# A change to a kernel

A Trainium2 kernel in Tile for eight cores. Each change is traced through the code before it is run; then its result is given, and at the end why.

## The inputs

From the reference program:

~~~python
D_MODEL = 1024
BATCH = 1
SEQ = 2048
DEPTH = 1
HEAD_DIM = 64
FOX_HEADS = 8
DIFF_HEADS = 4
FOX_WIDTH = FOX_HEADS * HEAD_DIM
DIFF_WIDTH = DIFF_HEADS * 2 * HEAD_DIM
MIX_WIDTH = FOX_WIDTH + DIFF_WIDTH
IN_WIDTH = 3 * FOX_WIDTH + FOX_HEADS + 3 * DIFF_WIDTH
D_FF = ((8 * D_MODEL // 3 + 255) // 256) * 256
BLOCK_Q = 128
EPS = 1e-6
kernel_name = "fox_diffattn_hybrid_adaln"
_drawn_inputs = setup_float32
def setup_float32(seed: int = 0) -> dict:
    key = jax.random.key(0)
    ks = jax.random.split(key, 20)
    f32 = jnp.float32
    nrm = lambda k, shape, s: jax.random.normal(k, shape, f32) * s
    d = D_MODEL
    return {
        "x": nrm(ks[0], (BATCH, SEQ, d), 1.0),
        "c": nrm(ks[1], (BATCH, d), 1.0),
        "ln1_g": 1.0 + nrm(ks[2], (DEPTH, d), 0.02),
        "ln2_g": 1.0 + nrm(ks[3], (DEPTH, d), 0.02),
        "w_ada": nrm(ks[4], (DEPTH, d, 6 * d), 0.5 * d ** -0.5),
        "b_ada": nrm(ks[5], (DEPTH, 6 * d), 0.02),
        "w_in": nrm(ks[6], (DEPTH, d, IN_WIDTH), d ** -0.5),
        "b_f": 1.5 + nrm(ks[7], (DEPTH, FOX_HEADS), 0.1),
        "fox_qk_g": 1.0 + nrm(ks[8], (DEPTH, 2, HEAD_DIM), 0.02),
        "diff_qk_g": 1.0 + nrm(ks[9], (DEPTH, 2, HEAD_DIM), 0.02),
        "diff_lam": nrm(ks[10], (DEPTH, 4, HEAD_DIM), 0.1),
        "diff_norm_g": 1.0 + nrm(ks[11], (DEPTH, 2 * HEAD_DIM), 0.02),
        "w_out": nrm(ks[12], (DEPTH, MIX_WIDTH, d), MIX_WIDTH ** -0.5),
        "w_gate": nrm(ks[13], (DEPTH, d, D_FF), d ** -0.5),
        "w_up": nrm(ks[14], (DEPTH, d, D_FF), d ** -0.5),
        "w_down": nrm(ks[15], (DEPTH, D_FF, d), D_FF ** -0.5),
    }
def setup_float32(seed=0):
    import zlib
    import numpy as np
    out = dict(_drawn_inputs(seed))
    spreads = {}
    factors = {'ln1_g': 8.0,
     'ln2_g': 8.0,
     'b_f': 8.0,
     'fox_qk_g': 8.0,
     'diff_qk_g': 8.0,
     'diff_lam': 3.723,
     'diff_norm_g': 26.131}
    for name, (base, spread) in spreads.items():
        noise = np.random.default_rng([zlib.crc32(name.encode()), seed]).standard_normal(out[name].shape)
        drawn = base * np.exp(spread * noise) if base else spread * noise
        out[name] = __import__('jax').numpy.asarray(drawn.astype(out[name].dtype))
    for name, factor in factors.items():
        out[name] = (out[name] * factor).astype(out[name].dtype)
    return out
def setup_inputs():
    return {k: jnp.asarray(v).astype(jnp.bfloat16) for k, v in setup_float32(0).items()}
~~~

## The kernel

This version passes the check below. Lines that stand in the diff are not repeated here, as marked.

~~~python
import numpy as np
import concourse.bass as bass
import concourse.tile as tile
from concourse import mybir
AF = mybir.ActivationFunctionType
ALU = mybir.AluOpType
AX = mybir.AxisListType
BF = mybir.dt.bfloat16
FH = mybir.dt.float16
F32 = mybir.dt.float32
PSUM = bass.MemoryType.PSUM
ALL = [list(range(8))]
D = 1024
S = 2048
NF = 22
EPS = 1e-6
# ... lines 17 to 28 stand in the diff
    for r in range(8):
        for t in range(16):
            tab[r, :, t] = slopes[r] / SC * (128 * t + pidx)
        tab[r, :, 16] = 1.0 if r % 2 == 0 else 0.0
        tab[r, :, 17] = 0.0 if r % 2 == 0 else 1.0
    tabd = nc.inline_tensor(tab, name="percore")
    cst = np.zeros((128, 4, 128), np.float32)
    cst[:, 0] = np.eye(128)
    cst[:, 1] = pidx[:, None] <= pidx[None, :]
    cst[:, 2] = np.where(pidx[:, None] <= pidx[None, :], 0.0, NEG)
    cst[:, 3] = np.where(pidx[None, :] <= pidx[:, None], 0.0, NEG)
    cstd = nc.inline_tensor(cst, name="consts")
    with (
        tc.tile_pool(name="perm", bufs=1) as perm,
        tc.tile_pool(name="psum", bufs=1, space=PSUM) as pp,
        tc.tile_pool(name="dram", bufs=1, space=bass.MemoryType.DRAM) as dram,
    ):
        csf = perm.tile([128, 2, 128], F32, name="csf")
        idf = csf[:, 0, :]
        trif = csf[:, 1, :]
        idb = perm.tile([128, 128], BF, name="idb")
# ... lines 50 to 62 stand in the diff
        g1b = perm.tile([128, D], BF, name="g1b")
        g2b = perm.tile([128, D], BF, name="g2b")
        mod48 = perm.tile([128, 48], F32, name="mod48")
# ... lines 66 to 125 stand in the diff
        for g in range(2):
            nc.sync.dma_start(
                xown[:, g, :],
                xv[g][:, bass.ds(pid, 1), :, :].rearrange("a s p d -> a (s p) d"),
            )
        nc.sync.dma_start(wout[:], ins["w_out"][0].rearrange("(k p) n -> p k n", p=128))
        gsrc = ins["w_gate"][0].rearrange("(k p) n -> p k n", p=128)
        for k in range(8):
            nc.sync.dma_start(gate[:, k, :], gsrc[:, k, :])
        xT = {}
        def xtrans(t):
            c, q = divmod(t, 4)
            if q == 0:
                xT[c] = early.tile([128, 8, 512], BF, name=f"xT{c}", tag=f"xT{c}")
            ps = pp.tile([128, 8, 128], BF, name="psx", tag=("s1", "s2")[t % 2], bufs=2)
            for k in range(8):
                nc.tensor.transpose(ps[:, k, :], xn[t][:, 128 * k:128 * k + 128], idb[:])
            if t % 3 == 2:
# ... lines 144 to 153 stand in the diff
        nc.vector.reciprocal(small[:, 8:16], small[:, 0:8])
# ... lines 155 to 194 stand in the diff
        for k in range(8):
            nc.tensor.matmul(psbias[:], shb[:, k, :], wraw[:, k, :], start=(k == 0), stop=(k == 7))
        bbc = early.tile([128, 449], F32, name="bbc")
        nc.vector.tensor_copy(bbc[:], psbias[:])
        nc.vector.tensor_tensor(bbc[:, 256:257], bbc[:, 256:257], bfb[:], ALU.add)
        psg = pp.tile([64, 4], BF, name="psg", tag="tp")
        nc.tensor.transpose(psg[:], gqt[:], idb[0:4, 0:4])
        gk = perm.tile([97, 2], F32, name="gk")
        gt4 = perm.tile([64, 4], F32, name="gt4")
        nc.vector.tensor_copy(gt4[:], psg[:])
        nc.vector.memset(gk[:], 1.0)
        for i in range(2):
            nc.vector.scalar_tensor_tensor(gk[0:64, i:i + 1], gt4[:, 2 * i:2 * i + 1], 0.125,
                                           gt4[:, 2 * i + 1:2 * i + 2], ALU.mult, ALU.mult)
        lprod = early.tile([128, 2, 64], F32, name="lprod")
        lsum = early.tile([128, 2], F32, name="lsum")
        sj = perm.tile([128, 1], F32, name="sj")
        lv = lamb[:].rearrange("p (a b) f -> p a b f", b=2)
        nc.vector.tensor_tensor(lprod[:], lv[:, :, 0, :], lv[:, :, 1, :], ALU.mult)
        nc.vector.tensor_reduce(lsum[:], lprod[:], axis=AX.X, op=ALU.add)
        nc.scalar.activation(lsum[:], lsum[:], AF.Exp)
# ... lines 216 to 236 stand in the diff
            nc.gpsimd.memset(stg[i][:, :, 0, 64:66], SC)
            nc.gpsimd.memset(stg[i][:, :, 2, 64:65], SC)
            nc.gpsimd.memset(stg[i][:, :, 1, 96:97], SC)
            nc.gpsimd.memset(stg[i][:, :, 3, 96:97], SC)
            nc.gpsimd.memset(mst[i][:], 0.0)
        Q, K = [], []
        for c in range(4):
            Q.append([att.tile([97, 512], FH, name=f"Q{m}{c}") for m in range(2)])
            K.append([att.tile([97, 512], FH, name=f"K{m}{c}") for m in range(2)])
        carry = att.tile([128, 4], F32, name="carry")
# ... lines 247 to 269 stand in the diff
            nc.scalar.activation(az[:], az[:], AF.Ln, bias=1.0)
            nc.vector.scalar_tensor_tensor(lf[:], zf, 0.0, az[:], ALU.min, ALU.subtract)
            pscum = pp.tile([128, 4], F32, name="pscum", tag="tp")
            nc.tensor.matmul(pscum[:], trif, lf[:], start=True, stop=False)
            for q in range(3):
# ... lines 275 to 288 stand in the diff
                for q in range(4):
                    nc.tensor.transpose(ps[:, 128 * q:128 * q + 128], st[:, q, i, 0:97], idh[:])
                if dst is Q:
                    nc.vector.tensor_copy(dst[c][m][0:96, :], ps[0:96, :])
                else:
                    nc.scalar.activation(dst[c][m][:], ps[:], AF.Copy, scale=gk[:, m:m + 1])
                yield 512
        def pass1(c):
            pm = att.tile([128, 2, 4, 4], F32, name="pm", tag="pm", bufs=2)
            for m in range(2):
                for q in range(4):
                    for kc in range(c + 1):
                        n = 512 if kc < c else 128 * (q + 1)
                        ps = pp.tile([128, 512], F32, name="ps1", tag="s1", bufs=2)
                        nc.tensor.matmul(ps[:, 0:n], Q[c][m][0:66, 128 * q:128 * q + 128], K[kc][m][0:66, 0:n], start=True, stop=True)
                        if kc < c:
                            nc.vector.tensor_reduce(pm[:, m, q, kc:kc + 1], ps[:], axis=AX.X, op=ALU.max)
                        else:
                            jk = att.tile([128, 512], BF, name="jk", tag="jk", bufs=1)
                            nc.vector.tensor_tensor_reduce(jk[:, 0:n], ps[:, 0:n], cmask[:, 512 - n:512], 1.0, NEG, ALU.add, ALU.max, pm[:, m, q, kc:kc + 1])
                        yield n
            mx = att.tile([128, 2, 4], F32, name="mx", tag="mx", bufs=2)
            nc.vector.tensor_reduce(mx[:], pm[:, :, :, 0:c + 1], axis=AX.X, op=ALU.max)
            ms = mst[c % 2]
            for m, col in ((0, 96), (1, 32)):
                nc.vector.tensor_scalar(ms[:, :, col], mx[:, m, :], -1.0 / SC, None, ALU.mult)
            ps = pp.tile([128, 512], FH, name="psmx", tag="tp")
            for q in range(4):
                nc.tensor.transpose(ps[:, 128 * q:128 * q + 128], ms[:, q, :], idh[:])
            nc.vector.tensor_copy(Q[c][0][96:97, :], ps[96:97, :])
            nc.scalar.copy(Q[c][1][96:97, :], ps[32:33, :])
            yield 512
        def pass2(c):
            po = [pp.tile([128, 512], F32, name=f"po{i}", tag=f"po{i}") for i in range(2)]
            fox = [po[1][:, 129 + 65 * q:129 + 65 * q + 65] for q in range(4)]
            dif = [po[0][:, 129 * q:129 * q + 129] for q in range(3)] + [po[1][:, 0:129]]
            started = [False, False]
            nk = 4 * c + 4
            for m in (0, 1):
                for kt in range(nk):
                    q0 = max(0, kt - 4 * c)
                    n = 512 - 128 * q0
                    ps = pp.tile([128, 512], F32, name="ps2", tag="s2", bufs=2)
                    kc, ki = divmod(kt, 4)
                    nc.tensor.matmul(ps[:, 0:n], K[kc][m][:, 128 * ki:128 * ki + 128], Q[c][m][:, 128 * q0:512], start=True, stop=(kt < 4 * c))
                    if kt >= 4 * c:
                        nc.tensor.matmul(ps[:, 0:128], idb[:], maskT[:], start=False, stop=True)
                    pt = att.tile([128, 512], BF, name="pt", tag="pt", bufs=4)
                    nc.scalar.activation(pt[:, 0:n], ps[:, 0:n], AF.Exp)
                    for q in range(q0, 4):
                        if m == 0:
                            o, b, rhs = fox[q], 1, V[:, kt, 0:65]
                        else:
                            o, b, rhs = dif[q], (0 if q < 3 else 1), V[:, kt, 65:194]
                        nc.tensor.matmul(o, pt[:, 128 * (q - q0):128 * (q - q0) + 128], rhs, start=not started[b],
                                         stop=(kt == 4 * c + q), skip_group_check=True)
                        started[b] = True
                    yield n + (n // 128) * (65 if m == 0 else 129)
            at = att.tile([128, 4, 192], BF, name="at", tag="at", bufs=2)
            ri = att.tile([128, 8], F32, name="ri", tag="ri", bufs=2)
            fx = po[1][:, 129:389].rearrange("p (q e) -> p q e", e=65)
            d3 = po[0][:, 0:387].rearrange("p (q e) -> p q e", e=129)
            nc.vector.reciprocal(ri[:, 0:4], fx[:, :, 0])
            nc.vector.reciprocal(ri[:, 4:7], d3[:, :, 128])
            nc.vector.reciprocal(ri[:, 7:8], po[1][:, 128:129])
            nc.vector.tensor_scalar(ri[:, 4:8], ri[:, 4:8], sj[:], None, ALU.mult)
            nc.vector.tensor_tensor(at[:, :, 0:64], fx[:, :, 1:65], ri[:, 0:4].unsqueeze(2).to_broadcast([128, 4, 64]), ALU.mult)
            nc.vector.tensor_tensor(at[:, 0:3, 64:192], d3[:, :, 0:128], ri[:, 4:7].unsqueeze(2).to_broadcast([128, 3, 128]), ALU.mult)
            nc.vector.tensor_scalar(at[:, 3, 64:192], po[1][:, 0:128], ri[:, 7:8], None, ALU.mult)
            rv = recv[c // 2][64 * (c % 2):64 * (c % 2) + 64, :, :]
            with tc.collective(replica_groups=ALL, shared_outs=[rv], sems=1) as cc:
                inc = cc.remote_dma_broadcast_einops(rv, at[:], remote_sem=cc.sems[0], rearrange="R (S pl) q c -> S (q pl) R c")
                cc.wait_inc(cc.sems[0], inc, acquire=[rv])
            yield 0
        tot_in = 4 * 8 * 449 + 4 * 512
        def tot1(c):
            return 8 * 512 * c + 2 * 1280 + 512
        def tot2(c):
            return (8 * c) * 512 + 2 * 1280 + (16 * c + 10) * 194
        def merge(*streams):
            live = [[0, tot, g] for g, tot in streams]
            while live:
                s = min(live, key=lambda e: e[0] / e[1])
                try:
# ... lines 373 to 382 stand in the diff
        up = late.tile([128, 8, 2816], BF, name="up")
# ... lines 384 to 395 stand in the diff
            rstd_of(s4[:], s4[:], 128)
            dn = late.tile([128, 4, 128], BF, name="dn", tag="dn", bufs=1)
            nc.vector.tensor_tensor(dn[:], dsum[:], s4[:].unsqueeze(2).to_broadcast([128, 4, 128]), ALU.mult)
            ps = pp.tile([128, 8, 128], BF, name="psmt", tag="tp")
            fo = late.tile([128, 4, 128], BF, name="fo", tag="fo", bufs=1)
            nc.gpsimd.tensor_copy(fo[:].rearrange("p a (j c) -> p a j c", j=2), rv[:, :, :, 0:64])
            for k in range(4):
                nc.tensor.transpose(ps[:, k, :], fo[:, k, :], idb[:])
            for k in range(4):
                nc.tensor.transpose(ps[:, 4 + k, :], dn[:, k, :], idb[:])
            mixT = late.tile([128, 8, 128], BF, name="mixT", tag="mh", bufs=1)
# ... lines 407 to 413 stand in the diff
                nc.vector.tensor_tensor(x2[:, g, hs], po[:], g1b[:, hs], ALU.mult)
                nc.vector.tensor_tensor(x2[:, g, hs], x2[:, g, hs], xown[:, g, hs], ALU.add)
            s1 = late.tile([128, 1], F32, name="s1", tag="s1t", bufs=2)
            hn = late.tile([128, D], BF, name="hn", tag="mh", bufs=1)
            nc.scalar.activation(hn[:], x2[:, g, :], AF.Square, accum_out=s1[:])
            rstd_of(s1[:], s1[:], D)
            nc.scalar.activation(hn[:], x2[:, g, :], AF.Copy, scale=s1[:])
            ps = pp.tile([128, 8, 128], BF, name="psht", tag="tp")
            for k in range(8):
                nc.tensor.transpose(ps[:, k, :], hn[:, 128 * k:128 * k + 128], idb[:])
            ht = late.tile([128, 8, 128], BF, name=f"h2T{g}")
# ... lines 425 to 433 stand in the diff
        down = late2.tile([128, NF, D], BF, name="down")
# ... lines 435 to 468 stand in the diff
        late2p.__exit__(None, None, None)
        latep.__exit__(None, None, None)
~~~

## The check

Each version is built for the chip and then run in the instruction-level simulator with its race detector on. The run must end, and the outputs must be finite and agree with the reference within bounds. A version can fail by a data race, a semaphore race, a deadlock, NaN or inf, wrong values, a read of memory that it has not written, or a refusal by the build. The simulator fills memory that was never written with NaN and refuses most reads of bytes that still belong to an earlier tile. Tile gives a tile its slot at its first write; tiles of one tag take their slots in the order in which the code first writes them, while other ready work may be reordered; a deadlock over slots is found when the kernel is built.

## Change 1, to the kernel above

~~~diff
--- before.py
+++ after.py
@@ -17,12 +17,11 @@
 SC = 64.0
 NEG = -1.0e30
 def input_shard_spec():
-    return {"w_ada": (None, None, ("core_a", "core_b", "hbm"))}
+    return {}
 def kernel(tc, ins, outs):
     nc = tc.nc
     out = outs[0]
     pid = nc.sync.partition_id()
-    pidg = nc.gpsimd.partition_id()
     slopes = np.array([2.0 ** (-2.0 * (r // 2 + 1)) for r in range(8)])
     pidx = np.arange(128)
     tab = np.zeros((8, 128, 18), np.float32)
@@ -50,13 +49,11 @@
         idh = perm.tile([128, 128], FH, name="idh")
         onesf = perm.tile([128, 128], F32, name="onesf")
         onesb = perm.tile([128, 128], BF, name="onesb")
-        cmask = perm.tile([128, 512], BF, name="cmask")
-        maskT = perm.tile([128, 128], BF, name="maskT")
         pc = perm.tile([128, 18], F32, name="pc")
         nc.vector.memset(onesf[:], 1.0)
         nc.vector.memset(onesb[:], 1.0)
         gate = perm.tile([128, 8, 2816], BF, name="gate")
-        wout = perm.tile([128, 8, D], BF, name="wout")
+        wout = perm.tile([128, 8, D], BF, name="wout", tag="wo")
         recv = [perm.tile([128, 8, 192], BF, name=f"recv{g}") for g in range(2)]
         xown = perm.tile([128, 2, D], BF, name="xown")
         x2 = perm.tile([128, 2, D], F32, name="x2")
@@ -66,60 +63,65 @@
         r16 = perm.tile([128, 16], F32, name="r16")
         a1 = perm.tile([128, 8], F32, name="a1")
         a2 = perm.tile([128, 8], F32, name="a2")
-        vecT = perm.tile([128, 73], F32, name="vecT")
+        vecT = perm.tile([128, 65], F32, name="vecT")
         small = perm.tile([128, 64], F32, name="small")
-        modrow = perm.tile([8, 128], F32, name="modrow")
-        modrecv = perm.tile([8, 8, 128], F32, name="modrecv")
+        modrow = perm.tile([4, 128], F32, name="modrow")
+        modrow2 = perm.tile([4, 128], F32, name="modrow2")
         gdn = perm.tile([128, 1], F32, name="gdn")
-        epsc = perm.tile([128, 1], F32, name="epsc")
-        nc.vector.memset(epsc[:], EPS)
         def rstd_of(dst, ssq, n):
-            nc.scalar.activation(dst, ssq, AF.Ln, bias=epsc[:], scale=1.0 / n)
-            nc.scalar.activation(dst, dst, AF.Exp, scale=-0.5)
+            nc.gpsimd.tensor_scalar(dst, ssq, 1.0 / n, EPS, ALU.mult, ALU.add)
+            nc.gpsimd.tensor_scalar(dst, dst, -0.5, None, ALU.pow)
         nc.scalar.preload_act_table_set("natural_log_exp_and_others")
         attp = tc.tile_pool(name="attp", bufs=1)
         att = attp.__enter__()
         earlyp = tc.tile_pool(name="early", bufs=1, side="right")
         early = earlyp.__enter__()
+        x0 = ins["x"][0]
+        vecc = early.tile([8, 128], BF, name="vecc")
         vec = early.tile([128, 128], BF, name="vec")
-        nc.sync.dma_start(csf[:], cstd[:, 0:2, :])
-        nc.sync.dma_start(vec[0:8, :], ins["c"][0].rearrange("(a b) -> a b", b=128))
-        nc.sync.dma_start(vec[8:16, :], ins["ln1_g"][0].rearrange("(a b) -> a b", b=128))
-        nc.sync.dma_start(vec[16:24, :], ins["ln2_g"][0].rearrange("(a b) -> a b", b=128))
-        nc.sync.dma_start(vec[24:72, :], ins["b_ada"][0].rearrange("(a b) -> a b", b=128))
-        nc.sync.dma_start(vec[72:73, :], ins["diff_norm_g"][0].unsqueeze(0))
+        modrecv = early.tile([4, 8, 128], F32, name="modrecv")
+        modrecv2 = att.tile([4, 8, 128], F32, name="modrecv2")
+        cmask = att.tile([128, 512], BF, name="cmask")
+        maskT = att.tile([128, 128], BF, name="maskT")
+        nc.scalar.dma_start(csf[:], cstd[:, 0:2, :])
+        nc.scalar.dma_start(vecc[:], ins["c"][0].rearrange("(a b) -> a b", b=128))
+        wada = early.tile([128, 8, 256], BF, name="wada", tag="xT2")
+        wsrc = ins["w_ada"][0].rearrange("(k p) n -> p k n", p=128)
+        nc.sync.dma_start(wada[:], wsrc[:, :, bass.ds(pid * 256, 256)])
         xst = early.tile([128, 2, D], BF, name="xst", tag="xT1")
-        x0 = ins["x"][0]
         nc.sync.dma_start(xst[:], x0[bass.ds(pid * 256, 256), :].rearrange("(q p) d -> p q d", p=128))
-        wada = [early.tile([128, 4, 768], BF, name=f"wada{i}", tag=f"xT{2 + i}") for i in range(2)]
-        wsrc = ins["w_ada"][0].rearrange("(k p) n -> p k n", p=128)
-        for k in range(0, 8, 2):
-            nc.sync.dma_start(wada[k // 4][:, k % 4:k % 4 + 2, :], wsrc[:, k:k + 2, :])
+        nc.scalar.dma_start(vec[0:8, :], ins["ln1_g"][0].rearrange("(a b) -> a b", b=128))
+        nc.scalar.dma_start(vec[16:64, :], ins["b_ada"][0].rearrange("(a b) -> a b", b=128))
+        nc.scalar.dma_start(vec[8:16, :], ins["ln2_g"][0].rearrange("(a b) -> a b", b=128))
+        nc.scalar.dma_start(vec[64:65, :], ins["diff_norm_g"][0].unsqueeze(0))
         xn = []
         def loadx(t):
             xt = early.tile([128, D], BF, name=f"xn{t}", tag="xn", bufs=5)
             nc.sync.dma_start(xt[:], x0[128 * t:128 * t + 128, :])
             xn.append(xt)
-        for t in range(4):
-            loadx(t)
         wraw = early.tile([128, 8, 449], BF, name="wraw")
         w0 = ins["w_in"][0].rearrange("(k p) n -> p k n", p=128)
         for dst, n, off in ((0, 64, pid * 64), (64, 64, pid * 64 + 512), (128, 64, pid * 64 + 1544),
                             (192, 64, pid * 64 + 2056), (256, 1, pid + 1536), (257, 64, pid * 64 + 1024),
                             (321, 128, (pid // 2) * 128 + 2568)):
             nc.sync.dma_start(wraw[:, :, dst:dst + n], w0[:, :, bass.ds(off, n)], allow_slow_non_contiguous=True)
-        nc.sync.dma_start(pc[:], tabd[bass.ds(pid, 1), :, :].rearrange("a p c -> (a p) c"))
+        for t in range(4):
+            loadx(t)
         bfb = early.tile([128, 1], BF, name="bfb")
         nc.sync.dma_start(bfb[:], ins["b_f"][:, bass.ds(pid, 1)].to_broadcast([128, 1]), allow_slow_non_contiguous=True)
+        nc.sync.dma_start(pc[:], tabd[bass.ds(pid, 1), :, :].rearrange("a p c -> (a p) c"))
         gqt = early.tile([4, 64], BF, name="gqt")
         nc.sync.dma_start(gqt[0:2, :], ins["fox_qk_g"][0])
         nc.sync.dma_start(gqt[2:4, :], ins["diff_qk_g"][0])
-        for t in range(4, 16):
-            loadx(t)
         lamb = early.tile([128, 4, 64], BF, name="lamb")
         nc.sync.dma_start(lamb[:], ins["diff_lam"][:].to_broadcast([128, 4, 64]))
         csl = early.tile([128, 2, 128], F32, name="csl")
         nc.sync.dma_start(csl[:], cstd[:, 2:4, :])
+        wadb = early.tile([128, 8, 512], BF, name="wadb", tag="xT3")
+        for t in range(4, 16):
+            loadx(t)
+            if t == 7:
+                nc.sync.dma_start(wadb[:], wsrc[:, :, bass.ds(pid * 512 + 2048, 512)])
         nc.vector.tensor_copy(idb[:], idf)
         nc.vector.tensor_copy(idh[:], idf)
         xv = x0.rearrange("(g a s p) d -> g a s p d", g=2, a=8, s=8)
@@ -144,10 +146,10 @@
                 nc.scalar.copy(xT[c][:, :, 128 * q:128 * q + 128], ps[:])
             else:
                 nc.vector.tensor_copy(xT[c][:, :, 128 * q:128 * q + 128], ps[:])
-        psv = pp.tile([128, 80], BF, name="psv", tag="tp")
-        nc.tensor.transpose(psv[:, 0:73], vec[0:73, :], idb[0:73, 0:73])
-        nc.vector.tensor_copy(vecT[:], psv[:, 0:73])
-        cT = vecT[:, 0:8]
+        psc = pp.tile([128, 8], BF, name="psc", tag="tp")
+        nc.tensor.transpose(psc[:], vecc[:], idb[0:8, 0:8])
+        cT = small[:, 24:32]
+        nc.vector.tensor_copy(cT, psc[:])
         nc.vector.tensor_scalar(small[:, 0:8], cT, -1.0, 80.0, ALU.mult, ALU.min)
         nc.scalar.activation(small[:, 0:8], small[:, 0:8], AF.Exp)
         nc.vector.tensor_scalar(small[:, 0:8], small[:, 0:8], 1.0, None, ALU.add)
@@ -155,40 +157,38 @@
         condh = perm.tile([128, 8], FH, name="condh")
         nc.vector.tensor_tensor(condh[:], cT, small[:, 8:16], ALU.mult)
         psm = pp.tile([128, 8], F32, name="psm", tag="u")
-        for j in range(6):
+        for j in range(2):
             for k in range(8):
-                nc.tensor.matmul(psm[:, j:j + 1], wada[k // 4][:, k % 4, 128 * j:128 * j + 128], condh[:, k:k + 1],
+                nc.tensor.matmul(psm[:, j:j + 1], wada[:, k, 128 * j:128 * j + 128], condh[:, k:k + 1],
                                  start=(k == 0), stop=(k == 7))
-        junk = early.tile([128, D], BF, name="junk")
+        junk = early.tile([128, 2, D], BF, name="junk", tag="wp")
         ss = small[:, 16:18]
-        for q in range(2):
-            nc.scalar.activation(junk[:], xst[:, q, :], AF.Square, accum_out=ss[:, q:q + 1])
-        pay = perm.tile([128, 8], F32, name="pay")
-        rstd_of(pay[:, 6:8], ss, D)
-        nc.vector.tensor_copy(pay[:, 0:6], psm[:, 0:6])
-        psr = pp.tile([8, 128], F32, name="psr", tag="tp")
+        nc.vector.tensor_tensor_reduce(junk[:, 0, :], xst[:, 0, :], xst[:, 0, :], 1.0, 0.0, ALU.mult, ALU.add, ss[:, 0:1])
+        nc.scalar.activation(junk[:, 1, :], xst[:, 1, :], AF.Square, accum_out=ss[:, 1:2])
+        pay = perm.tile([128, 4], F32, name="pay")
+        rstd_of(pay[:, 2:4], ss, D)
+        nc.vector.tensor_copy(pay[:, 0:2], psm[:, 0:2])
+        psr = pp.tile([4, 128], F32, name="psr", tag="tp")
         nc.tensor.transpose(psr[:], pay[:], idf)
         nc.vector.tensor_copy(modrow[:], psr[:])
         with tc.collective(replica_groups=ALL, shared_outs=[modrecv[:]], sems=1) as cc:
             inc = cc.remote_dma_broadcast_einops(modrecv[:], modrow[:], remote_sem=cc.sems[0], repeat="R p f -> S p R f")
             cc.wait_inc(cc.sems[0], inc, acquire=[modrecv[:]])
-        for t in range(16):
+        psv = pp.tile([128, 80], BF, name="psv", tag="tp")
+        nc.tensor.transpose(psv[:, 0:65], vec[0:65, :], idb[0:65, 0:65])
+        nc.vector.tensor_copy(vecT[:], psv[:, 0:65])
+        for t in range(4):
             xtrans(t)
-        psb = pp.tile([128, 8, 8], F32, name="psb", tag="tp")
+        psb = pp.tile([128, 8, 4], F32, name="psb", tag="tp")
         for r in range(8):
-            nc.tensor.transpose(psb[:, r, :], modrecv[:, r, :], csf[0:8, 0, 0:8])
-        nc.vector.tensor_tensor(mod48[:].rearrange("p (r j) -> p r j", j=6), psb[:, :, 0:6],
-                                vecT[:, 24:72].rearrange("p (r j) -> p r j", j=6), ALU.add)
-        nc.vector.tensor_copy(r16[:].rearrange("p (r j) -> p r j", j=2), psb[:, :, 6:8])
-        nc.vector.scalar_tensor_tensor(a1[:], mod48[:, 8:16], 1.0, vecT[:, 8:16], ALU.add, ALU.mult)
-        nc.vector.scalar_tensor_tensor(a2[:], mod48[:, 32:40], 1.0, vecT[:, 16:24], ALU.add, ALU.mult)
-        nc.vector.tensor_scalar(gdn[:], vecT[:, 72:73], 0.8, None, ALU.mult)
-        wp = early.tile([128, 8, 449], FH, name="wp")
+            nc.tensor.transpose(psb[:, r, :], modrecv[:, r, :], csf[0:4, 0, 0:4])
+        nc.vector.tensor_tensor(mod48[:, 0:16].rearrange("p (r j) -> p r j", j=2), psb[:, :, 0:2],
+                                vecT[:, 16:32].rearrange("p (r j) -> p r j", j=2), ALU.add)
+        nc.vector.tensor_copy(r16[:].rearrange("p (r j) -> p r j", j=2), psb[:, :, 2:4])
+        nc.vector.scalar_tensor_tensor(a1[:], mod48[:, 8:16], 1.0, vecT[:, 0:8], ALU.add, ALU.mult)
+        wp = early.tile([128, 8, 449], FH, name="wp", tag="wp")
         for k in range(8):
-            if k % 2 == 0:
-                nc.vector.tensor_scalar(wp[:, k, :], wraw[:, k, :], a1[:, k:k + 1], None, ALU.mult)
-            else:
-                nc.scalar.activation(wp[:, k, :], wraw[:, k, :], AF.Copy, scale=a1[:, k:k + 1])
+            nc.vector.tensor_scalar(wp[:, k, :], wraw[:, k, :], a1[:, k:k + 1], None, ALU.mult)
         shb = early.tile([128, 8, 128], FH, name="shb")
         nc.vector.tensor_copy(shb[:], mod48[:, 0:8].unsqueeze(2).to_broadcast([128, 8, 128]))
         psbias = pp.tile([128, 449], F32, name="psbias", tag="u")
@@ -216,21 +216,13 @@
         nc.vector.tensor_tensor(sj[:], lsum[:, 1:2], lsum[:, 0:1], ALU.subtract)
         nc.vector.tensor_scalar(sj[:], sj[:], -0.2, None, ALU.add)
         nc.vector.scalar_tensor_tensor(sj[:], sj[:], pc[:, 17:18], pc[:, 16:17], ALU.mult, ALU.add)
-        for dst, base in ((g1b, 16), (g2b, 40)):
-            for h in range(2):
-                dg = early.tile([128, 4, 128], BF, name="dg", tag="dg", bufs=2)
-                psd = pp.tile([128, 512], F32, name="psd", tag="s1", bufs=2)
-                for i in range(4):
-                    nc.vector.tensor_scalar(dg[:, i, :], idb[:], mod48[:, base + 4 * h + i:base + 4 * h + i + 1], None, ALU.mult)
-                nc.tensor.matmul(psd[:], onesb[:], dg[:].rearrange("p a b -> p (a b)"), start=True, stop=True)
-                nc.scalar.copy(dst[:, 512 * h:512 * h + 512], psd[:])
         nc.vector.memset(cmask[:, 0:384], 0.0)
         nc.vector.tensor_copy(cmask[:, 384:512], csl[:, 1, :])
         nc.vector.tensor_copy(maskT[:], csl[:, 0, :])
         V = att.tile([128, 16, 194], BF, name="V")
         nc.gpsimd.memset(V[:, :, 0:1], 1.0)
         nc.gpsimd.memset(V[:, :, 193:194], 1.0)
-        stg = [att.tile([128, 4, 4, 98], FH, name=f"stg{i}") for i in range(2)]
+        stg = [early.tile([128, 4, 4, 98], FH, name=f"stg{i}") for i in range(2)]
         mst = [att.tile([128, 4, 128], FH, name=f"mst{i}") for i in range(2)]
         for i in range(2):
             nc.gpsimd.memset(stg[i][:, :, :, 64:98], 0.0)
@@ -247,23 +239,23 @@
         nc.vector.memset(carry[:, 0:1], 0.0)
         def inproj(c):
             st = stg[c % 2]
-            ssq = att.tile([128, 4, 4], F32, name="ssq", tag="ssq", bufs=2)
-            u = att.tile([128, 4, 257], F32, name="u", tag="u", bufs=2)
+            ssq = early.tile([128, 4, 4], F32, name="ssq", tag="ssq", bufs=2)
+            u = early.tile([128, 4, 257], F32, name="u", tag="u", bufs=2)
             for q in range(4):
                 t = 4 * c + q
-                ps = pp.tile([128, 449], F32, name="psu", tag="u")
+                ps = pp.tile([128, 449], F32, name="psu", tag=("u", "po0", "po1")[t % 3])
                 for k in range(8):
                     nc.tensor.matmul(ps[:], xT[c][:, k, 128 * q:128 * q + 128], wp[:, k, :], start=(k == 0), stop=(k == 7))
                 nc.vector.scalar_tensor_tensor(u[:, q, :], ps[:, 0:257], r16[:, t:t + 1], bbc[:, 0:257], ALU.mult, ALU.add)
                 nc.vector.scalar_tensor_tensor(V[:, t, 1:193], ps[:, 257:449], r16[:, t:t + 1], bbc[:, 257:449], ALU.mult, ALU.add)
-                sq = att.tile([128, 4, 64], F32, name="sq", tag="sq", bufs=2)
+                sq = early.tile([128, 4, 64], F32, name="sq", tag="sq", bufs=2)
                 nc.scalar.activation(sq[:], u[:, q, 0:256].rearrange("p (a b) -> p a b", b=64), AF.Square)
                 nc.vector.tensor_reduce(ssq[:, q, :], sq[:], axis=AX.X, op=ALU.add)
                 yield 8 * 449
-            rs = att.tile([128, 4, 4], F32, name="rs", tag="rs", bufs=2)
+            rs = early.tile([128, 4, 4], F32, name="rs", tag="rs", bufs=2)
             rstd_of(rs[:], ssq[:], 64)
-            az = att.tile([128, 4], F32, name="az", tag="az", bufs=2)
-            lf = att.tile([128, 4], F32, name="lf", tag="lf", bufs=2)
+            az = early.tile([128, 4], F32, name="az", tag="az", bufs=2)
+            lf = early.tile([128, 4], F32, name="lf", tag="lf", bufs=2)
             zf = u[:, :, 256]
             nc.vector.scalar_tensor_tensor(az[:], zf, -1.0, zf, ALU.mult, ALU.min)
             nc.scalar.activation(az[:], az[:], AF.Exp)
@@ -275,14 +267,14 @@
                 nc.tensor.matmul(pscum[:, q + 1:4], onesf[:], lf[:, q:q + 1].to_broadcast([128, 3 - q]), start=False, stop=False)
             nc.tensor.matmul(pscum[:], onesf[:], carry[:, c:c + 1].to_broadcast([128, 4]), start=False, stop=True)
             if c < 3:
-                ls = att.tile([128, 1], F32, name="ls", tag="ls", bufs=2)
+                ls = early.tile([128, 1], F32, name="ls", tag="ls", bufs=2)
                 nc.vector.tensor_reduce(ls[:], lf[:], axis=AX.X, op=ALU.add)
                 nc.vector.tensor_tensor(carry[:, c + 1:c + 2], carry[:, c:c + 1], ls[:], ALU.add)
             nc.vector.tensor_scalar(st[:, :, 1, 64], pscum[:], -1.0 / SC, None, ALU.mult)
             nc.vector.scalar_tensor_tensor(st[:, :, 1, 65], pscum[:], -1.0 / SC, st[:, :, 1, 64], ALU.mult, ALU.subtract)
             nc.gpsimd.tensor_copy(st[:, :, 3, 64], pc[:, 4 * c:4 * c + 4])
             for q in range(4):
-                nc.vector.tensor_tensor(st[:, q, :, 0:64], u[:, q, 0:256].rearrange("p (a b) -> p a b", b=64),
+                nc.gpsimd.tensor_tensor(st[:, q, :, 0:64], u[:, q, 0:256].rearrange("p (a b) -> p a b", b=64),
                                         rs[:, q, :].unsqueeze(2).to_broadcast([128, 4, 64]), ALU.mult)
             for i, (dst, m) in enumerate(((Q, 0), (K, 0), (Q, 1), (K, 1))):
                 ps = pp.tile([97, 512], FH, name="psq", tag="tp")
@@ -373,10 +365,30 @@
                     s[0] += next(s[2])
                 except StopIteration:
                     live.remove(s)
-        merge((inproj(0), tot_in))
-        merge((inproj(1), tot_in), (pass1(0), tot1(0)))
-        merge((inproj(2), tot_in), (pass1(1), tot1(1)), (pass2(0), tot2(0)))
-        merge((inproj(3), tot_in), (pass1(2), tot1(2)), (pass2(1), tot2(1)))
+        def run(*streams):
+            for st_ in streams:
+                for _ in st_:
+                    pass
+        run(inproj(0))
+        for t in range(4, 8):
+            xtrans(t)
+        run(inproj(1))
+        for t in range(8, 12):
+            xtrans(t)
+        run(pass1(0), inproj(2))
+        psm2 = pp.tile([128, 8], F32, name="psm2", tag="tp")
+        for j in range(4):
+            for k in range(8):
+                nc.tensor.matmul(psm2[:, j:j + 1], wadb[:, k, 128 * j:128 * j + 128], condh[:, k:k + 1],
+                                 start=(k == 0), stop=(k == 7))
+        pay2 = perm.tile([128, 4], F32, name="pay2")
+        nc.vector.tensor_copy(pay2[:], psm2[:, 0:4])
+        psr2 = pp.tile([4, 128], F32, name="psr2", tag="tp")
+        nc.tensor.transpose(psr2[:], pay2[:], idf)
+        nc.vector.tensor_copy(modrow2[:], psr2[:])
+        for t in range(12, 16):
+            xtrans(t)
+        run(inproj(3), pass1(1))
         earlyp.__exit__(None, None, None)
         latep = tc.tile_pool(name="late", bufs=1, side="right", reuse_waits="tile")
         late = latep.__enter__()
@@ -384,12 +396,31 @@
         usrc = ins["w_up"][0].rearrange("(k p) n -> p k n", p=128)
         for k in range(8):
             nc.sync.dma_start(up[:, k, :], usrc[:, k, :])
+        with tc.collective(replica_groups=ALL, shared_outs=[modrecv2[:]], sems=1) as cc:
+            inc = cc.remote_dma_broadcast_einops(modrecv2[:], modrow2[:], remote_sem=cc.sems[0], repeat="R p f -> S p R f")
+            cc.wait_inc(cc.sems[0], inc, acquire=[modrecv2[:]])
+        def mods2():
+            psb = pp.tile([128, 8, 4], F32, name="psb2", tag="tp")
+            for r in range(8):
+                nc.tensor.transpose(psb[:, r, :], modrecv2[:, r, :], csf[0:4, 0, 0:4])
+            nc.vector.tensor_tensor(mod48[:, 16:48].rearrange("p (r j) -> p r j", j=4), psb[:],
+                                    vecT[:, 32:64].rearrange("p (r j) -> p r j", j=4), ALU.add)
+            nc.vector.scalar_tensor_tensor(a2[:], mod48[:, 32:40], 1.0, vecT[:, 8:16], ALU.add, ALU.mult)
+            nc.vector.tensor_scalar(gdn[:], vecT[:, 64:65], 0.8, None, ALU.mult)
+            for dst, base, f in ((g1b, 16, 1.0), (g2b, 40, 0.5)):
+                for h in range(2):
+                    dg = late.tile([128, 4, 128], BF, name="dg", tag="dg", bufs=2)
+                    psd = pp.tile([128, 512], F32, name="psd", tag="u")
+                    for i in range(4):
+                        nc.vector.tensor_scalar(dg[:, i, :], idb[:], mod48[:, base + 4 * h + i:base + 4 * h + i + 1], f, ALU.mult, ALU.mult)
+                    nc.tensor.matmul(psd[:], onesb[:], dg[:].rearrange("p a b -> p (a b)"), start=True, stop=True)
+                    nc.scalar.copy(dst[:, 512 * h:512 * h + 512], psd[:])
         h2T = [None, None]
         def outproj(g):
             rv = recv[g][:].rearrange("p (h j) c -> p h j c", j=2)
             dsum = late.tile([128, 4, 128], F32, name="dsum", tag="dsum", bufs=1)
             nc.vector.tensor_tensor(dsum[:], rv[:, :, 0, 64:192], rv[:, :, 1, 64:192], ALU.add)
-            dsq = late.tile([128, 4, 128], F32, name="dsq", tag="sl", bufs=2)
+            dsq = late.tile([128, 4, 128], F32, name="dsq", tag="yt", bufs=2)
             nc.scalar.activation(dsq[:], dsum[:], AF.Square)
             s4 = late.tile([128, 4], F32, name="s4", tag="s4", bufs=2)
             nc.vector.tensor_reduce(s4[:], dsq[:], axis=AX.X, op=ALU.add)
@@ -407,7 +438,7 @@
             nc.vector.tensor_copy(mixT[:, 0:4, :], ps[:, 0:4, :])
             nc.vector.tensor_scalar(mixT[:, 4:8, :], ps[:, 4:8, :], gdn[:], None, ALU.mult)
             for h in range(2):
-                po = pp.tile([128, 512], F32, name="pso", tag=f"po{h}")
+                po = pp.tile([128, 512], F32, name="pso", tag="u")
                 for k in range(8):
                     nc.tensor.matmul(po[:], mixT[:, k, :], wout[:, k, 512 * h:512 * h + 512], start=(k == 0), stop=(k == 7))
                 hs = slice(512 * h, 512 * h + 512)
@@ -425,9 +456,12 @@
             for k in range(8):
                 nc.vector.tensor_scalar(ht[:, k, :], ps[:, k, :], a2[:, k:k + 1], mod48[:, 24 + k:25 + k], ALU.mult, ALU.add)
             h2T[g] = ht
-        merge((pass1(3), tot1(3)), (pass2(2), tot2(2)))
+        run(pass2(0), pass2(1))
+        mods2()
+        merge((pass1(2), tot1(2)), (pass1(3), tot1(3) * 2))
+        run(pass2(2))
         outproj(0)
-        merge((pass2(3), tot2(3)))
+        run(pass2(3))
         attp.__exit__(None, None, None)
         late2p = tc.tile_pool(name="late2", bufs=1, reuse_waits="tile")
         late2 = late2p.__enter__()
@@ -435,34 +469,43 @@
         dsrc = ins["w_down"][0].rearrange("(f p) n -> p f n", p=128)
         for f in range(0, NF, 2):
             nc.sync.dma_start(down[:, f:f + 2, :], dsrc[:, f:f + 2, :])
-        outproj(1)
-        for g in range(2):
-            actT = late.tile([128, NF, 128], BF, name="actT", tag="actT", bufs=1)
-            for f0 in range(0, NF, 4):
-                nf = min(4, NF - f0)
-                pg = pp.tile([128, 4, 128], F32, name="pg", tag="s1", bufs=2)
-                pu = pp.tile([128, 4, 128], F32, name="pu", tag="s2", bufs=2)
-                for w, p in ((gate, pg), (up, pu)):
-                    for i in range(nf):
+        ntile = [0]
+        def gateup(g, tags):
+            actT = late.tile([128, NF, 128], BF, name=f"actT{g}")
+            for f0 in range(0, NF, 2):
+                tg = tags[ntile[0] % len(tags)]
+                ntile[0] += 1
+                ps = pp.tile([128, 4, 128], F32, name="pgu", tag=tg, bufs=(2 if tg in ("s1", "s2") else 1))
+                for w, b in ((gate, 0), (up, 2)):
+                    for i in range(2):
                         f = f0 + i
                         for k in range(8):
-                            nc.tensor.matmul(p[:, i, :], w[:, k, 128 * f:128 * f + 128], h2T[g][:, k, :], start=(k == 0), stop=(k == 7))
-                sl = late.tile([128, 4, 128], F32, name="sl", tag="sl", bufs=2)
-                nc.scalar.activation(sl[:, 0:nf, :], pg[:, 0:nf, :], AF.Silu)
-                nc.vector.tensor_tensor(actT[:, f0:f0 + nf, :], sl[:, 0:nf, :], pu[:, 0:nf, :], ALU.mult)
-            og = late.tile([128, D], BF, name="og", tag="mh", bufs=1)
+                            nc.tensor.matmul(ps[:, b + i, :], w[:, k, 128 * f:128 * f + 128], h2T[g][:, k, :], start=(k == 0), stop=(k == 7))
+                sl = late.tile([128, 2, 128], F32, name="sl", tag="sl", bufs=3)
+                nc.scalar.activation(sl[:], ps[:, 0:2, :], AF.Tanh, scale=0.5)
+                nc.vector.scalar_tensor_tensor(sl[:], sl[:], 1.0, ps[:, 0:2, :], ALU.add, ALU.mult)
+                nc.vector.tensor_tensor(actT[:, f0:f0 + 2, :], sl[:], ps[:, 2:4, :], ALU.mult)
+            return actT
+        acts = [None, None]
+        acts[0] = gateup(0, ("u", "s1", "s1"))
+        outproj(1)
+        acts[1] = gateup(1, ("s2", "s1"))
+        for g in range(2):
+            actT = acts[g]
+            og8g = perm.tile([128, 2, 8, 512], BF, name=f"og8{g}", tag="wo")
             for h in range(2):
                 py = pp.tile([128, 512], F32, name="py", tag=f"po{h}")
                 for f in range(NF):
                     nc.tensor.matmul(py[:], actT[:, f, :], down[:, f, 512 * h:512 * h + 512], start=(f == 0), stop=(f == NF - 1))
                 hs = slice(512 * h, 512 * h + 512)
-                yt = late.tile([128, 512], F32, name="yt", tag="sl", bufs=2)
+                og = late.tile([128, 512], BF, name="og", tag="og", bufs=2)
+                yt = late.tile([128, 512], F32, name="yt", tag="yt", bufs=2)
                 nc.vector.tensor_tensor(yt[:], py[:], g2b[:, hs], ALU.mult)
-                nc.vector.tensor_tensor(og[:, hs], yt[:], x2[:, g, hs], ALU.add)
-                og8 = late2.tile([128, 8, 512], BF, name="og8", tag="og8", bufs=1)
-                with tc.collective(replica_groups=ALL, shared_outs=[og8[:]], sems=1) as cc:
-                    inc = cc.remote_dma_broadcast_einops(og8[:], og[:, hs], remote_sem=cc.sems[0], repeat="R p f -> S p R f")
-                    cc.wait_inc(cc.sems[0], inc, acquire=[og8[:]])
+                nc.vector.tensor_tensor(og[:], yt[:], x2[:, g, hs], ALU.add)
+                og8 = og8g[:, h]
+                with tc.collective(replica_groups=ALL, shared_outs=[og8], sems=1) as cc:
+                    inc = cc.remote_dma_broadcast_einops(og8, og[:], remote_sem=cc.sems[0], repeat="R p f -> S p R f")
+                    cc.wait_inc(cc.sems[0], inc, acquire=[og8])
                 ov = out[0].rearrange("(g a s p) d -> g a p s d", g=2, a=8, s=8)
                 for a in range(8):
                     nc.sync.dma_start(ov[g, a][:, :, hs], og8[16 * a:16 * a + 16, :, :])
~~~

### Trace

**Step 1. The diff, hunk by hunk.**
- `input_shard_spec` becomes `{}`; `pidg` goes.
- `cmask`, `maskT` move to `att`; `wout` gets tag `wo`.
- `vecT` is 65 wide; `modrow`/`modrecv` have 4 rows; `modrow2`, `modrecv2` are new; `epsc` goes; `rstd_of` moves to GpSimd with `ALU.pow`.
- Load order changes; some loads go on the scalar queue; `wada` (tag `xT2`) and `wadb` (tag `xT3`) replace the list.
- `psc` feeds `cT` in `small[:, 24:32]`; `psm` has 2 columns; `junk` shares tag `wp`.
- Only `xtrans(0..3)` come early; `psb` is [128, 8, 4].
- The gate broadcast moves to `mods2`; `stg` and inproj scratch move to `early`; `psu` rotates over `u`, `po0`, `po1`.
- The schedule changes to `run(...)`; a second modulation collective is added.
- `dsq` takes tag `yt`; `pso` takes `u`.
- `gateup` packs gate and up into one bank and uses Tanh; `og8` becomes halves of a `wo` tile.

**Step 2. Modulation columns.** Without sharding, `w_ada` has 6144 columns. Core 0 takes 0..255, core 3 768..1023, core 7 1792..2047: chunks 2r+j, matching `"p (r j) -> p r j", j=2` on `mod48[:, 0:16]`. `wadb` starts at `pid * 512 + 2048`; core 7 ends at 3584+2048+512 = 6144, in bounds. Chunks are 16+4r+j, matching `mod48[:, 16:48]` with `j=4`. The bias rows sit at `vec[16:64]`, so chunk 0 reads `vecT[:, 16:32]` and chunk 16 reads `vecT[:, 32:64]`. `ln1` is 0:8, `ln2` 8:16, diff norm 64: every later slice agrees.

**Step 3. First payload.** `pay` holds two chunks and two rstd values. `xst` holds rows `pid*256 + 128q`, so t = 2r+q, which is the `r16` order. Transposing [128, 4] gives [4, 128]; back through `csf[0:4, 0, 0:4]` gives [128, 4]. `psv` transposes 65 bf16 columns: the PSUM page of the Trainium skill says an odd count zeroes the next half-word. That is column 65 of an 80-wide tile, and only 0:65 is copied. `small[:, 24:32]` overlaps neither 0:16 nor 16:18.

**Step 4. Operands on their engines.** Does GpSimd meet PSUM? `rstd_of` takes `ss`, `ssq`, `s4`, `s1`, all SBUF. The moved `nc.gpsimd.tensor_tensor(st...)` reads `u` and `rs`, SBUF. `tensor_tensor_reduce` on `xst` writes bf16 junk with its sum in fp32 `ss[:, 0:1]`. In `gateup`, each Vector instruction has one PSUM input. For pow on GpSimd the Trainium skill does not say; a small doubt stays.

**Step 5. Does the sync queue lock over `xn`?** Five slots: `loadx(0..4)` go at once; `loadx(5)` waits for `xtrans(0)`. What `xtrans(0..3)` and `inproj(0)` need from this queue besides `xn` (`wada`, `xst`, `wraw`, `bfb`, `pc`, `gqt`) is issued ahead of it. `wadb` follows `loadx(7)` in the code, which needs `xtrans(2)`; its reader `psm2` comes after `inproj(2)`. `loadx(15)` needs `xtrans(10)`, which precedes `inproj(2)`. `xown`, `wout` and `gate` come after it in the code and are first read in `outproj` and `gateup`. No cycle.

**Step 6. Shared early slots.** `xT1`: `xst` is last read by the Square before `xtrans(4)`. `xT2`: `wada` is read by `psm` before `xtrans(8)`. `xT3`: `wadb` is read by `psm2`, written before `xtrans(12)`. Tag `wp`: `junk` is never read. All in first-write order.

**Step 7. SBUF bytes, padded to 32.**
- perm: constants and `pc` 2400, gate 45056, `wo` 16384, recv 6144, xown 4096, x2 8192, g1b+g2b 4096, small tiles 2112; total 88480.
- att: modrecv2 4096, cmask+maskT 1280, V 6208, mst 2048, Q and K 16384, carry 32, pm+mx 320, jk 1024, pt 4096, at 3072, ri 64; total 38624.
- early: vecc+vec 512, modrecv 4096, xT 32768, xn 10240, wraw+wp 14400, bfb+gqt+lamb+csl 1696, shb 2048, bbc 1824, lprod+lsum 544, stg 6272, u 8256, sq 2048, ssq/rs/az/lf/ls 448; total 85152.

The sum is 212256 against about 212,800: about 550 bytes to spare. The passing code by the same count is 211520. The SBUF page of the Trainium skill gives about 208 KiB usable, so this fits, narrowly.

Late phase: up 45056, dg 2048, dsum 2048, yt 4096, dn+fo 2048, mh 2048, h2T 4096, actT 11264, sl 3072, og 2048, small 128: 77952. With perm and down 45056: 211488. It fits.

**Step 8. Early pool exit.** Is anything in `early` read later? `stg`, `u`, `ssq` are read only by `inproj`, which ends with `inproj(3)`. `cmask` and `maskT` were copied out of `csl` into `att`. `modrow2`, `pay2`, `sj`, `gk` are perm. Nothing dangles.

**Step 9. PSUM.** Tags: s1×2, s2×2, tp, u, po0, po1 = 8 banks. `psu` for t = 0, 1, 2 takes u, po0, po1, and all `inproj` runs precede `pass2`. `psd` and `pso` take `u` in turn, each read before the next. `pgu` has [4, 128] fp32 = 2048 bytes; its four groups run one after another, each finishing k = 7 before the next `start`, so cleared bits harm no open sum. `gateup(0)` uses u, s1, s1; its last `u` tile is read before `outproj(1)` writes `pso`.

**Step 10. Attention order.** `pass1(1)` follows `inproj(3)` and needs K[0..1]. `pass2(0)` and `pass2(1)` read row 96 of Q[0], Q[1], written in `pass1`. The merged `pass1(2)` and `pass1(3)` hold two `pm` tiles, with `bufs=2`, and use `mst[0]` and `mst[1]`. `jk`, `psmx` and `ps1` are consumed within one step. `outproj(0)` needs `recv[0]` from chunks 0 and 1, and `g1b`, `a2`, `gdn`, `mod48[24:32]` from `mods2`, which runs before it.

**Step 11. Silu.** tanh(g/2)+1 times g is 2·silu(g). The spare 2 is cancelled by `g2b` built with `f` = 0.5; `g1b` uses 1.0. `NF` = 22 gives 11 pairs, f0 up to 20, no remainder.

**Step 12. Collectives.** Ten in one program order on all cores. The second needs only `modrow2`, made before it, so no core waits on a later step of another. Could peers write `og8g` while `wout` is read? The slot comes at the first write, after `outproj(1)` in order; `shared_outs=[og8]` declares that write. Tile `og81` waits for the output DMAs of `og80`. The halves h = 0, 1 are disjoint 8192-byte ranges, each acquired by its own `cc.wait_inc`. How ready signals are formed is not printed; the former `og8` with `bufs=1` also had its slot reused under that declaration, which is support rather than proof.

**Step 13. Weighing.** No fault is found. The riskiest new access is the remote write into the `wo` slot over `wout`, closed by `shared_outs=[og8]` with `tag="wo"` first written after `outproj(1)`. Left over are the narrow byte margin (H) and pow on GpSimd (H), then an ordering slip in the collectives (B). The forecast is that the version passes.

Verdict before the run: it passes the check (chance of passing: 81 in 100).

### Result

The version was refused by the build.

~~~text
AssertionError: tensor_scalar on nc.gpsimd: op0=pow and op1=bypass must each be one of bypass, add, subtract, mult, max, min, is_equal, is_gt, is_ge, is_le, is_lt, the Pool engine's TENSOR_SCALAR op set (neuron-cc: NCC_IXCG966 "Instruction engine check failed (Pool)"; a bit-vector op pair is a Vector-engine-only form there, NCC_IBIR766). not_equal and the bit-vector ops run on nc.vector.tensor_scalar; divide, pow, mod and abs_max on neither engine's tensor_scalar
~~~

## Trying a fix

The message refuses a `tensor_scalar` on `nc.gpsimd` with `op0=pow` and `op1=bypass`. That is the second line the change put into `rstd_of`, `nc.gpsimd.tensor_scalar(dst, dst, -0.5, None, ALU.pow)`, whose second operation is absent. The line above it uses `mult` and `add`, both in the printed set, and is legal. Steps 4 and 13 only doubted the power. Moving it to `nc.vector` would not help: the message bars `pow` from either engine's `tensor_scalar`. A repair has to turn mean square plus `EPS`, already in `dst`, into its power -0.5. ScalarE can do so as Exp(-0.5 * Ln(dst)), the two functions used before the change. One replacement inside `rstd_of` serves all its callers, keeps the GpSimd scaling and needs no `epsc`. No other printed line uses `ALU.pow`.

~~~diff
--- before.py
+++ after.py
@@ -71,5 +71,6 @@
         def rstd_of(dst, ssq, n):
             nc.gpsimd.tensor_scalar(dst, ssq, 1.0 / n, EPS, ALU.mult, ALU.add)
-            nc.gpsimd.tensor_scalar(dst, dst, -0.5, None, ALU.pow)
+            nc.scalar.activation(dst, dst, AF.Ln)
+            nc.scalar.activation(dst, dst, AF.Exp, scale=-0.5)
         nc.scalar.preload_act_table_set("natural_log_exp_and_others")
         attp = tc.tile_pool(name="attp", bufs=1)
~~~

The refused operation is gone, and Ln followed by Exp at scale -0.5 gives the same power of a positive number. No tile is added, so the count of 212256 bytes is unchanged. Tile orders the GpSimd write before the in-place activations. The new risk is small; the rest of the change was never simulated, so an ordering fault in the shared slots, the collectives or the narrow space margin may still show. Chance of passing: 80 in 100.

The patched version passed the check.

The build now accepts the version and the check ends cleanly, so the rest of the change had no second fault that the check sees; it was not run on a chip. The patch cures the fault. It gives up half of the move to GpSimd: both activations are back on ScalarE, and only the scaling and `EPS` stay on Pool. Passing `EPS` as the bias of Ln would also serve; the code before the change held it in the tile `epsc`.

## Why change 1 failed

An ALU operation must be in the set that its engine accepts for that instruction form; the refusal itself prints this set for Pool. Before the change `rstd_of` ran as two ScalarE activations, `AF.Ln` and `AF.Exp`, so no power was ever asked of `tensor_scalar`. The message does not say which call tripped; likely it is the first in code order, `rstd_of(pay[:, 2:4], ss, D)`.

On a chip. The build refuses this version, so no program exists and nothing reaches a chip.

The trace in hindsight. Step 4 went wrong. It named the very place, with "a small doubt stays", and left it open after settling only that the operands are in SBUF. Whether an operation is legal for its engine and instruction form is a separate question from where the operands live. The diff showed a new operation on a new engine, and nothing printed in the passing kernel uses `ALU.pow` on any engine. Step 13 then ranked the remote write into the `wo` slot as riskiest and the power as a leftover, and forecast a pass, though an illegal operation fails on every schedule. Step 1 also misstates `psm`: the tile keeps 8 columns, of which the changed loop writes 2; nothing turns on it.

The patched version kept the `wo` slot, the collectives and the narrow space margin as they were, and passed.

To carry over. When a change puts arithmetic on another engine or into another instruction form, check each ALU op against the set that the engine accepts for that form, apart from operand memory; `pow` is legal in `tensor_scalar` on neither GpSimd nor VectorE.
